# A change to a kernel

A Trainium2 kernel in Tile for eight cores. Each change is traced through the code before it is run; then its result is given, and at the end why.

## The inputs

From the reference program:

~~~python
D_MODEL = 1024
BATCH = 1
SEQ = 512
DEPTH = 2
GRID_W = 64
CTX_LEN = 256
N_MIXERS = 2
HGRN_HEAD_DIM = 128
HGRN_HEADS = D_MODEL // HGRN_HEAD_DIM
CHUNK = 64
CONV_WIDTH = 3
D_FF = 4 * D_MODEL
N_REC_LAYERS = (DEPTH + N_MIXERS - 1) // N_MIXERS
N_CONV_LAYERS = DEPTH // N_MIXERS
EPS = 1e-6
kernel_name = 'hybrid_hgrn2_shortconv_dit'
_first_inputs = setup_float32
_narrow_inputs = setup_float32
_drawn_inputs = setup_float32
def setup_float32(seed: int = 0) -> dict:
    key = jax.random.key(0)
    ks = jax.random.split(key, 19)
    nrm = jax.random.normal
    f32 = jnp.float32
    d = D_MODEL
    return {
        'x': nrm(ks[0], (BATCH, SEQ, d), f32),
        'c': nrm(ks[1], (BATCH, d), f32),
        'ctx': nrm(ks[2], (BATCH, CTX_LEN, d), f32),
        'c_ctx': nrm(ks[3], (d,), f32),
        'ada_w': nrm(ks[4], (DEPTH, d, 6 * d), f32) * (0.5 * d ** -0.5),
        'ada_b': 0.02 * nrm(ks[5], (DEPTH, 6 * d), f32),
        'norm1': 1.0 + 0.02 * nrm(ks[6], (DEPTH, d), f32),
        'norm2': 1.0 + 0.02 * nrm(ks[7], (DEPTH, d), f32),
        'norm_f': 1.0 + 0.02 * nrm(ks[8], (d,), f32),
        'mlp_w1': nrm(ks[9], (DEPTH, d, D_FF), f32) * d ** -0.5,
        'mlp_w2': nrm(ks[10], (DEPTH, D_FF, d), f32) * D_FF ** -0.5,
        'hgrn_w_in': nrm(ks[11], (N_REC_LAYERS, d, 5 * d), f32) * d ** -0.5,
        'hgrn_lb': nrm(ks[12], (2, N_REC_LAYERS, d), f32),
        'hgrn_gnorm': 1.0 + 0.02 * nrm(ks[13], (N_REC_LAYERS, d), f32),
        'hgrn_w_out': nrm(ks[14], (N_REC_LAYERS, d, d), f32) * d ** -0.5,
        'conv_w_in': nrm(ks[15], (N_CONV_LAYERS, d, 3 * d), f32) * d ** -0.5,
        'conv_w': nrm(ks[16], (N_CONV_LAYERS, CONV_WIDTH, d), f32) * CONV_WIDTH ** -0.5,
        'conv_b': 0.02 * nrm(ks[17], (N_CONV_LAYERS, d), f32),
        'conv_w_out': nrm(ks[18], (N_CONV_LAYERS, d, d), f32) * d ** -0.5,
    }
def setup_float32(seed=0):
    import zlib
    import numpy as np
    out = dict(_first_inputs(seed))
    spreads = {}
    factors = {}
    for name, (base, spread) in spreads.items():
        noise = np.random.default_rng([zlib.crc32(name.encode()), seed]).standard_normal(out[name].shape)
        drawn = base * np.exp(spread * noise) if base else spread * noise
        out[name] = __import__('jax').numpy.asarray(drawn.astype(out[name].dtype))
    for name, factor in factors.items():
        out[name] = (out[name] * factor).astype(out[name].dtype)
    return out
def setup_float32(seed=0):
    out = dict(_narrow_inputs(seed))
    wider = {'ctx': 12.0,
     'c_ctx': 12.0,
     'norm1': 5.23,
     'norm2': 4.9,
     'norm_f': 3.4,
     'hgrn_gnorm': 12.0,
     'conv_b': 11.34}
    for name, times in wider.items():
        mean = out[name].mean()
        out[name] = (mean + times * (out[name] - mean)).astype(out[name].dtype)
    return out
def setup_float32(seed=0):
    import zlib
    import numpy as np
    out = dict(_drawn_inputs(seed))
    spreads = {}
    factors = {}
    for name, (base, spread) in spreads.items():
        noise = np.random.default_rng([zlib.crc32(name.encode()), seed]).standard_normal(out[name].shape)
        drawn = base * np.exp(spread * noise) if base else spread * noise
        out[name] = __import__('jax').numpy.asarray(drawn.astype(out[name].dtype))
    for name, factor in factors.items():
        out[name] = (out[name] * factor).astype(out[name].dtype)
    return out
def setup_inputs():
    return {k: jnp.asarray(v).astype(jnp.bfloat16) for k, v in setup_float32(0).items()}
~~~

## The kernel

This version passes the check below. Parts that the changes do not touch are left out, as marked.

~~~python
import ml_dtypes
import numpy as np
from concourse import bass, mybir
ALL = ("core_a", "core_b", "hbm")
AF = mybir.ActivationFunctionType
ALU = mybir.AluOpType
BF = mybir.dt.bfloat16
F32 = mybir.dt.float32
I32 = mybir.dt.int32
GROUPS = [list(range(8))]
EPS = 1e-6
STREAMS = ((0, 128), (128, 256), (384, 128))
def constants():
    t, u = np.arange(128)[:, None], np.arange(128)[None, :]
    h = 64 * (u // 64)
    mats = [
        t == u,
        t <= u, t >= u,
        1.0 * (t <= u) - (t <= h + 31), 1.0 * (t >= u) - (t >= h + 32),
        t > u, t < u,
        np.ones((128, 128)),
    ]
    return np.concatenate([np.asarray(m, np.float32) for m in mats], axis=1).astype(ml_dtypes.bfloat16)
def input_shard_spec():
    return {}
def kernel(tc, ins, outs):
# ... lines 27 to 29 left out
    own = bass.ds(pid * 128, 128)
    def gate(dma, on):
        tc.add_manual_dep(
            dma.ins, on.ins.name,
            mybir.DependencyInfo(mybir.DependencyClass.Sync, mybir.DependencyReason.DATA),
            reason="load order",
        )
    with tc.sbuf_pool(name="w", bufs=1) as wp, \
            tc.psum_pool(name="ps", bufs=8) as pp:
        def psum(name, dt=F32, shape=(128, 512)):
            return pp.tile(list(shape), dt, name=name, tag="ps")
        ga_cm = tc.sbuf_pool(name="gla", bufs=1)
        ap = ga_cm.__enter__()
        xt = ap.tile([128, 6, 1024], BF, name="xt")
        xsrc = ins["x"][0].rearrange("(t p) d -> p t d", p=128)
        csrc = ins["ctx"][0].rearrange("(t p) d -> p t d", p=128)
        ada0 = wp.tile([128, 8, 256], BF, name="ada0")
        cst = wp.tile([128, 8, 128], BF, name="cst")
        cc = wp.tile([128, 2, 8], BF, name="cc")
# ... lines 49 to 55 left out
        ident, ones = cst[:, 0, :], cst[:, 7, :]
        RC, RD, RM = (cst[:, 1, :], cst[:, 2, :]), (cst[:, 3, :], cst[:, 4, :]), (cst[:, 5, :], cst[:, 6, :])
        vec = wp.tile([128, 40], BF, name="vec")
        vf = wp.tile([128, 40], F32, name="vf")
# ... lines 60 to 63 left out
        epst = wp.tile([128, 1], F32, name="epst")
        nc.vector.memset(epst[:], EPS)
        zer = wp.tile([128, 64], BF, name="zer")
        nc.vector.memset(zer[:], 0.0)
        cxs = []
        for s, (lo, T) in enumerate(STREAMS):
            cxs.append(wp.tile([128, T // 64, 66], BF, name=f"cx{s}"))
            nc.gpsimd.memset(cxs[s][:], 0.0)
        scs, q1z = [], []
        for d in range(2):
            sc = wp.tile([128, 4, 128], BF, name=f"scs{d}")
            nc.gpsimd.memset(sc[:], 0.0)
            scs.append(sc)
            qz = wp.tile([128, 8, 64], BF, name=f"q1z{d}")
            nc.gpsimd.memset(qz[:], 0.0)
            q1z.append(qz)
        order_cm = tc.manual_schedule(engines={mybir.EngineType.PE})
        order_cm.__enter__()
        hand = tc.manual_schedule(engines={mybir.EngineType.Activation, mybir.EngineType.DVE})
        hand.__enter__()
        ss = wp.tile([128, 6], F32, name="ss")
        rst = wp.tile([128, 6], F32, name="rst")
        hT = ap.tile([128, 8, 768], BF, name="hT")
        def squares(t, act):
            junk = ap.tile([128, 1024], BF, name="junk", bufs=2)
            if act:
                nc.scalar.activation(junk[:], xt[:, t, :], AF.Square, accum_out=ss[:, t:t + 1])
            else:
                nc.vector.scalar_tensor_tensor(out=junk[:], in0=xt[:, t, :], scalar=1.0, in1=xt[:, t, :],
                                               op0=ALU.mult, op1=ALU.mult, accum_out=ss[:, t:t + 1])
        squares(1, False)
        sil_e = wp.tile([128, 16], F32, name="sil_e")
        sil_l = wp.tile([128, 16], F32, name="sil_l")
# ... lines 97 to 99 left out
        sil = wp.tile([128, 8, 2], BF, name="sil")
        nc.vector.tensor_tensor(out=sil[:].rearrange("p k w -> p w k"), in0=cc[:],
                                in1=sil_e[:].rearrange("p (w k) -> p w k", w=2), op=ALU.mult)
        nc.vector.tensor_copy(vf[:, 0:2], vec[:, 0:2])
        def rms(i):
            sl = slice(2 * i, 2 * i + 2)
            nc.scalar.activation(rst[:, sl], ss[:, sl], AF.Ln, scale=1.0 / 1024, bias=epst[:])
            nc.scalar.activation(rst[:, sl], rst[:, sl], AF.Exp, scale=-0.5)
            for t in range(2 * i, 2 * i + 2):
                nc.vector.tensor_scalar(out=xt[:, t, :], in0=xt[:, t, :], scalar1=rst[:, t:t + 1], scalar2=None, op0=ALU.mult)
        def turned(i):
            pts = [psum("pt", dt=BF, shape=(128, 4, 256)) for _ in range(2)]
            for dt in range(8):
                for t in range(2):
                    nc.tensor.transpose(pts[dt // 4][:, dt % 4, 128 * t:128 * t + 128], xt[:, 2 * i + t, 128 * dt:128 * dt + 128], ident)
            return pts
        def modulated(i, pts):
            for dt in range(8):
                o, src, w = hT[:, dt, 256 * i:256 * i + 256], pts[dt // 4][:, dt % 4, :], i // 2
                if dt < 4:
                    nc.scalar.activation(o, src, AF.Identity, scale=am[:, dt, w:w + 1], bias=all1t[:, dt, w:w + 1])
                else:
                    nc.vector.tensor_scalar(out=o, in0=src, scalar1=am[:, dt, w:w + 1], scalar2=all1t[:, dt, w:w + 1],
                                            op0=ALU.mult, op1=ALU.add)
# ... lines 124 to 127 left out
        own1 = wp.tile([128, 2, 2], F32, name="own1")
        own1_i = nc.vector.tensor_tensor(out=own1[:], in0=psa[:], in1=vf[:, 0:2].unsqueeze(2).broadcast_to([128, 2, 2]), op=ALU.add)
        all1 = wp.tile([128, 8, 4], F32, name="all1")
        with tc.collective(replica_groups=GROUPS, shared_outs=[all1[:]], sems=1) as col:
            inc = col.remote_dma_broadcast_einops(all1[:], own1[:].rearrange("p a b -> p (a b)"), remote_sem=col.sems[0], repeat="R p f -> S p R f")
            col.wait_inc(col.sems[0], inc, acquire=[all1[:]])
        all1t = all1[:].rearrange("p r (j w) -> p (r j) w", w=2)
        squares(0, True)
        rms(0)
        pt0 = turned(0)
        squares(2, True)
        squares(3, False)
        am = wp.tile([128, 8, 2], F32, name="am")
        nc.vector.scalar_tensor_tensor(out=am[:], in0=all1t[:, 8:16, :], scalar=1.0,
                                       in1=vec[:, 32:40].unsqueeze(2).broadcast_to([128, 8, 2]), op0=ALU.add, op1=ALU.mult)
        rms(1)
        pt1 = turned(1)
        modulated(0, pt0)
        squares(4, True)
        squares(5, False)
        rms(2)
        pt2 = turned(2)
        modulated(1, pt1)
        modulated(2, pt2)
        hand.__exit__(None, None, None)
        win = wp.tile([128, 8, 5, 128], BF, name="win")
        wsrc = ins["hgrn_w_in"][0].rearrange("(k p) (j n) -> p k j n", p=128, j=5)
        for j in (0, 1, 3, 2, 4):
            gate(nc.sync.dma_start(out=win[:, :, j, :], in_=wsrc[:, :, j, own]), own1_i)
        with nc.allow_non_contiguous_dma("per-partition parameters"):
            for o, i in (
                (vec[:, 2:6], ins["ada_b"][0][bass.ds(pid * 512 + 2048, 512)].rearrange("(j p) -> p j", p=128)),
                (vec[:, 6:12], ins["ada_b"][1][bass.ds(pid * 768, 768)].rearrange("(j p) -> p j", p=128)),
                (vec[:, 12:14].unsqueeze(2), ins["norm1"].rearrange("l (r p) -> p l r", p=128)[:, :, bass.ds(pid, 1)]),
                (vec[:, 14:16].unsqueeze(2), ins["norm2"].rearrange("l (r p) -> p l r", p=128)[:, :, bass.ds(pid, 1)]),
                (vec[:, 16:19].unsqueeze(2), ins["conv_w"][0].rearrange("l (r p) -> p l r", p=128)[:, :, bass.ds(pid, 1)]),
                (vec[:, 19:20], ins["conv_b"][0].rearrange("(r p) -> p r", p=128)[:, bass.ds(pid, 1)]),
                (vec[:, 20:21], ins["hgrn_gnorm"][0].rearrange("(r p) -> p r", p=128)[:, bass.ds(pid, 1)]),
                (vec[:, 21:22], ins["norm_f"].rearrange("(r p) -> p r", p=128)[:, bass.ds(pid, 1)]),
            ):
                nc.sync.dma_start(out=o, in_=i)
        nc.gpsimd.tensor_copy(vf[:, 2:22], vec[:, 2:22])
        adaR = [wp.tile([128, 8, 512], BF, name="adaR0"), wp.tile([128, 8, 768], BF, name="adaR1")]
# ... lines 171 to 176 left out
        taps = wp.tile([128, 3, 128], BF, name="taps")
        for j in range(3):
            nc.gpsimd.tensor_scalar(out=taps[:, j, :], in0=ident, scalar1=vf[:, 16 + j:17 + j], scalar2=None, op0=ALU.mult)
        xo = wp.tile([128, 4, 128], BF, name="xo")
        nc.sync.dma_start(out=xo[:], in_=xsrc[:, :, own])
        held = {}
        def load(name, shape, pairs):
            tl = wp.tile(shape, BF, name=name)
            held[name] = [nc.sync.dma_start(out=o, in_=i) for o, i in pairs(tl)]
            return tl
        wo = load("wo", [128, 8, 128], lambda tl: [(tl[:], ins["hgrn_w_out"][0].rearrange("(k p) n -> p k n", p=128)[:, :, own])])
        def load_mlp(l):
            w1 = load(f"w1_{l}", [128, 8, 512], lambda tl: [
                (tl[:, 4 * i:4 * i + 4, :], ins["mlp_w1"][l].rearrange("(k p) n -> p k n", p=128)[:, 4 * i:4 * i + 4, bass.ds(pid * 512, 512)])
                for i in range(2)])
            w2 = load(f"w2_{l}", [128, 4, 1024], lambda tl: [
                (tl[:, 2 * i:2 * i + 2, :], ins["mlp_w2"][l][bass.ds(pid * 512, 512), :].rearrange("(k p) n -> p k n", p=128)[:, 2 * i:2 * i + 2, :])
                for i in range(2)])
            return w1, w2
        mlp_w = [load_mlp(0)]
        cin = load("cin", [128, 8, 3, 128], lambda tl: [
            (tl[:, :, j, :], ins["conv_w_in"][0].rearrange("(k p) (j n) -> p k j n", p=128, j=3)[:, :, j, own]) for j in range(3)])
        cwo = load("cwo", [128, 8, 128], lambda tl: [(tl[:], ins["conv_w_out"][0].rearrange("(k p) n -> p k n", p=128)[:, :, own])])
        mlp_w.append(load_mlp(1))
        gn = ap.tile([128, 6, 2, 128], BF, name="gn")
        kk = ap.tile([128, 6, 2, 128], BF, name="kk")
        for i in range(3):
            pz = psum("pz", shape=(128, 2, 256))
            for t in range(2):
                tok = slice(256 * i + 128 * t, 256 * i + 128 * t + 128)
                for k in range(8):
                    nc.tensor.matmul(pz[:, t, :], lhsT=hT[:, k, tok], rhs=win[:, k, 0:2, :].rearrange("p j n -> p (j n)"), start=k == 0, stop=k == 7)
            e = ap.tile([128, 2, 256], F32, name="ze", bufs=2)
            nc.scalar.activation(e[:], pz[:], AF.Exp, scale=-1.0)
            g = gn[:, 2 * i:2 * i + 2, :, :].rearrange("p t d n -> p t (d n)")
            nc.scalar.activation(g, e[:], AF.Ln, bias=1.0)
            nc.scalar.activation(e[:], g, AF.Exp, scale=-1.0)
            nc.vector.tensor_scalar(out=kk[:, 2 * i:2 * i + 2, :, :].rearrange("p t d n -> p t (d n)"), in0=e[:],
                                    scalar1=-1.0, scalar2=1.0, op0=ALU.mult, op1=ALU.add)
        def swish(j, name):
            px = psum(name + "x")
            for k in range(8):
                nc.tensor.matmul(px[:], lhsT=win[:, k, j, :], rhs=hT[:, k, 0:512], start=k == 0, stop=k == 7)
            e = ap.tile([128, 512], F32, name=name + "e")
            nc.scalar.activation(e[:], px[:], AF.Exp, scale=-1.0)
            nc.scalar.activation(e[:], e[:], AF.Ln, bias=1.0)
            s = ap.tile([128, 512], BF, name=name + "s")
            nc.scalar.activation(s[:], e[:], AF.Exp, scale=-1.0)
            return px, s
        def swished(px, s, name):
            o = ap.tile([128, 512], BF, name=name + "o")
            nc.vector.tensor_tensor(out=o[:], in0=px[:], in1=s[:], op=ALU.mult)
            return o
        qs = swished(*swish(3, "q"), "q")
        EARLY, LATE = (0, 64), (64, 0)
        ORDER = ([0, 1, 2, 3], [3, 2, 1, 0])
        def decays(d):
# ... lines 234 to 245 left out
            A1 = ap.tile([128, 4, 128], BF, name=f"A1{d}")
            A2 = ap.tile([128, 4, 128], BF, name=f"A2{d}")
            Aq = ap.tile([128, 4, 128], BF, name=f"Aq{d}")
            Ak = ap.tile([128, 4, 128], BF, name=f"Ak{d}")
# ... lines 250 to 253 left out
            dec = ap.tile([128, 2, 4], F32, name=f"dec{d}")
# ... lines 255 to 258 left out
            k1 = ap.tile([128, 4, 128], BF, name=f"k1{d}")
            nc.vector.tensor_tensor(out=k1[:], in0=pkt[:], in1=A2[:], op=ALU.mult)
            ko = ap.tile([128, 4, 64], BF, name=f"ko{d}")
            nc.vector.tensor_tensor(out=ko[:], in0=k1[:, :, early:early + 64], in1=dec[:, 1, :].unsqueeze(2).broadcast_to([128, 4, 64]), op=ALU.mult)
            k2 = ap.tile([128, 4, 128], BF, name=f"k2{d}")
            nc.vector.tensor_tensor(out=k2[:], in0=kk[:, 0:4, d, :], in1=Ak[:], op=ALU.mult)
            q3 = qs[:].rearrange("p (t s) -> p t s", s=128)
            q1 = ap.tile([128, 4, 128], BF, name=f"q1{d}")
# ... lines 267 to 269 left out
            q2 = ap.tile([128, 4, 128], BF, name=f"q2{d}")
# ... lines 271 to 278 left out
        Ec = ap.tile([128, 2, 2, 128], BF, name="Ec")
        nc.scalar.activation(Ec[:], pec[:], AF.Exp, scale=-1.0)
        k2c = ap.tile([128, 2, 2, 128], BF, name="k2c")
        nc.vector.tensor_tensor(out=k2c[:], in0=Ec[:], in1=kk[:, 4:6, :, :].rearrange("p t d n -> p d t n"), op=ALU.mult)
        vT = ap.tile([128, 6, 128], BF, name="vT")
        def values(tiles, name):
            pv = psum(name, shape=(128, len(tiles), 128))
            for i, t in enumerate(tiles):
                for k in range(8):
                    nc.tensor.matmul(pv[:, i, :], lhsT=hT[:, k, 128 * t:128 * t + 128], rhs=win[:, k, 2, :], start=k == 0, stop=k == 7)
            nc.vector.tensor_copy(vT[:, tiles[0]:tiles[-1] + 1, :], pv[:])
# ... lines 290 to 293 left out
        own2 = wp.tile([128, 4], F32, name="own2"), wp.tile([128, 6], F32, name="own2b")
        all2 = wp.tile([128, 8, 4], F32, name="all2"), wp.tile([128, 8, 6], F32, name="all2b")
        fab = [t[:].rearrange("p r j -> p (r j)") for t in all2]
        mods = wp.tile([128, 10], F32, name="mods")
        scl = wp.tile([128, 3], F32, name="scl")
        shf = wp.tile([128, 3, 8], BF, name="shf")
        g2s = wp.tile([128, 2], BF, name="g2s")
        def ada_rest(l):
            n = (4, 6)[l]
            psr = psum(f"psr{l}", shape=(128, n))
            for j in range(n):
                for k in range(8):
                    nc.tensor.matmul(psr[:, j:j + 1], lhsT=adaR[l][:, k, 128 * j:128 * j + 128], rhs=sil[:, k, 0:1], start=k == 0, stop=k == 7)
            r = nc.vector.tensor_tensor(out=own2[l][:], in0=psr[:], in1=vf[:, 2 + 4 * l:6 + 6 * l], op=ALU.add)
            with tc.collective(replica_groups=GROUPS, shared_outs=[all2[l][:]], sems=1) as col:
                inc = col.remote_dma_broadcast_einops(all2[l][:], own2[l][:], remote_sem=col.sems[0], repeat="R p f -> S p R f")
                col.wait_inc(col.sems[0], inc, acquire=[all2[l][:]])
            return r
        def modulations(l):
            nc.vector.tensor_copy(mods[:, 4 * l:4 + 6 * l].unsqueeze(2), fab[l].rearrange("p (j r) -> p j r", r=8)[:, :, bass.ds(pid, 1)])
            for i, j, n in ((0, 2, 14),) if l == 0 else ((1, 5, 13), (2, 8, 15)):
                nc.vector.tensor_scalar(out=scl[:, i:i + 1], in0=mods[:, j:j + 1], scalar1=1.0, scalar2=vf[:, n:n + 1], op0=ALU.add, op1=ALU.mult)
            for i, lo in ((0, 8),) if l == 0 else ((1, 0), (2, 24)):
                nc.vector.tensor_copy(shf[:, i, :], fab[l][:, lo:lo + 8])
            if l == 1:
                nc.vector.tensor_copy(g2s[:, 0:1], mods[:, 9:10])
                nc.vector.tensor_tensor(out=g2s[:, 1:2], in0=mods[:, 9:10], in1=g2s[:, 0:1], op=ALU.subtract)
        def shift_bias(i, w, n, name):
            pb = psum(name, shape=(128, n))
            for j in range(n):
                for k in range(8):
                    nc.tensor.matmul(pb[:, j:j + 1], lhsT=w(k, j), rhs=shf[:, i, k:k + 1], start=k == 0, stop=k == 7)
            b = wp.tile([128, n], F32, name=name + "b")
            nc.vector.tensor_copy(b[:], pb[:])
            return b
        def fill(n):
            pf = psum("fill")
            for _ in range(n):
                nc.tensor.matmul(pf[:], lhsT=ident, rhs=cst[:, 0:4, :].rearrange("p a b -> p (a b)"), start=True, stop=True)
        brow, bias_ps = [None, None], [None, None]
        def mlp_bias(l, ks=range(8)):
            if ks[0] == 0:
                bias_ps[l] = psum("pb", shape=(1, 512))
            for k in ks:
                nc.tensor.matmul(bias_ps[l][:], lhsT=shf[:, 2 * l, k:k + 1], rhs=mlp_w[l][0][:, k, :], start=k == 0, stop=k == 7)
            if ks[-1] == 7:
                brow[l] = wp.tile([1, 512], BF, name=f"brow{l}")
                nc.scalar.activation(brow[l][:], bias_ps[l][:], AF.Copy)
        dve = tc.manual_schedule(engines={mybir.EngineType.DVE})
        dve.__enter__()
        gate(held["w2_0"][0], ada_rest(0))
        gpart = swish(4, "g")
        Sbs, Ss, pus = [], [], []
        for d in range(2):
# ... lines 348 to 350 left out
            for i in range(3):
                t = ORDER[d][i]
                nc.tensor.matmul(pu[:, 1 + i, :], lhsT=dk[d][3][:, t, :], rhs=vT[:, t, :], start=True, stop=True)
            S = ap.tile([128, 4, 128], F32, name=f"S{d}")
            nc.scalar.activation(S[:, 0, :], pu[:, 0, :], AF.Copy)
            Ss.append(S)
            pus.append(pu)
# ... lines 358 to 362 left out
        for d in range(2):
            Sb = ap.tile([128, 4, 128], BF, name=f"Sb{d}")
            nc.gpsimd.tensor_copy(Sb[:], Ss[d][:])
            Sbs.append(Sb)
        for d in range(2):
# ... lines 368 to 370 left out
            for t in range(4):
                for half in range(2):
                    for b in range(2):
                        r = 64 * half + 32 * b
                        cs = slice(64 * half, 64 * half + 64)
                        rhs = q1[:, t, cs] if b == d else q1z[d][:, 2 * t + half, :]
                        nc.tensor.matmul(psc[r:r + 32, t, cs], lhsT=k1[:, t, r:r + 32], rhs=rhs, start=True, stop=True, tile_position=(0, r))
                es, ls = slice(early, early + 64), slice(late, late + 64)
                nc.tensor.matmul(psc[es, t, ls], lhsT=ko[:, t, :], rhs=q1[:, t, ls], start=True, stop=True, tile_position=(0, early))
                nc.tensor.matmul(psc[ls, t, es], lhsT=k1[:, t, ls], rhs=zer[:], start=True, stop=True, tile_position=(0, late))
            nc.vector.copy_predicated(out=scs[d][:], mask=RC[d].bitcast(mybir.dt.uint16).unsqueeze(1).broadcast_to([128, 4, 128]), data=psc[:])
        xT = wp.tile([128, 512], F32, name="xT")
        pxo = psum("pxo", dt=BF, shape=(128, 512))
        for t in range(4):
            nc.tensor.transpose(pxo[:, 128 * t:128 * t + 128], xo[:, t, :], ident)
        nc.scalar.activation(xT[:], pxo[:], AF.Copy)
        ada_rest(1)
        gs = swished(*gpart, "g")
        modulations(0)
        pos = [psum(f"po{s}", shape=(128, T)) for s, (lo, T) in enumerate(STREAMS)]
        chunk = [(s, slice(u, u + 128)) for s, (lo, T) in enumerate(STREAMS) for u in range(0, T, 128)]
        for d in range(2):
            for t, (s, cols) in enumerate(chunk):
                nc.tensor.matmul(pos[s][:, cols], lhsT=vT[:, t, :], rhs=scs[d][:, t, :], start=d == 0 and cols.start == 0, stop=False, skip_group_check=True)
        for t, (s, cols) in enumerate(chunk):
            for d in range(2):
                nc.tensor.matmul(pos[s][:, cols], lhsT=Sbs[d][:, ORDER[d].index(t), :], rhs=dk[d][5][:, t, :], start=False, stop=d == 1, skip_group_check=True)
        ob = wp.tile([128, 512], BF, name="ob")
        for s, (lo, T) in enumerate(STREAMS):
            sl = slice(lo, lo + T)
            osq = ap.tile([128, T], BF, name=f"osq{s}")
            nc.scalar.activation(osq[:], pos[s][:], AF.Square)
            pm = psum("pm", shape=(128, T))
            nc.tensor.matmul(pm[:], lhsT=ones, rhs=osq[:], start=True, stop=True)
            og = ap.tile([128, T], F32, name=f"og{s}")
            nc.vector.scalar_tensor_tensor(out=og[:], in0=pos[s][:], scalar=vf[:, 20:21], in1=gs[:, sl], op0=ALU.mult, op1=ALU.mult)
            ors = ap.tile([128, T], F32, name=f"ors{s}")
            nc.scalar.activation(ors[:], pm[:], AF.Ln, scale=1.0 / 128, bias=epst[:])
            nc.scalar.activation(ors[:], ors[:], AF.Exp, scale=-0.5)
            nc.vector.tensor_tensor(out=ob[:, sl], in0=og[:], in1=ors[:], op=ALU.mult)
        modulations(1)
        dve.__exit__(None, None, None)
        mlp_bias(0, range(0, 5))
        ga_cm.__exit__(None, None, None)
        st_cm = tc.sbuf_pool(name="streams", bufs=1, reuse_waits="tile")
        ap = st_cm.__enter__()
        class Stream:
            def __init__(self, s, lo, T):
                self.s, self.lo, self.T, self.TT, self.G, self.cx = s, lo, T, T // 128, 256 // T, cxs[s]
            def tile(self, shape, dt, name, tag=None):
                return (wp if tag == "full1" else ap).tile(shape, dt, name=f"{name}_{self.s}", tag=f"{tag or name}_{self.s}")
        def exchange(st, pairs, form):
            with tc.collective(replica_groups=GROUPS, shared_outs=[d for d, _, _ in pairs], sems=len(pairs), stream=f"s{st.s}") as col:
                incs = [col.remote_dma_broadcast_einops(d, src, remote_sem=col.sems[i], **{form: pat}) for i, (d, src, pat) in enumerate(pairs)]
                for i, (d, _, _) in enumerate(pairs):
                    col.wait_inc(col.sems[i], incs[i], acquire=[d])
        def gather(st, name, src, tag):
            full = st.tile([128, 8, st.T], BF, name, tag)
            exchange(st, [(full[:], src, "R p f -> S p R f")], "repeat")
            return full
        def linear(ps, w, src):
            n = len(src)
            for k in range(n):
                nc.tensor.matmul(ps, lhsT=w(k), rhs=src[k], start=k == 0, stop=k == n - 1)
        def as_row(cols, name):
            pw = psum(name + "p", shape=(128, 128))
            for i in range(len(cols)):
                nc.tensor.matmul(pw[:], lhsT=cols[i].broadcast_to([128, 128]), rhs=ident, start=i == 0, stop=i == len(cols) - 1)
            row = wp.tile([128, 128], F32, name=name)
            nc.scalar.activation(row[:], pw[:], AF.Copy)
            return row
        def mean_sq(st, cols=128):
            pr = psum("pr", shape=(cols, st.T))
            for i in range(2):
                nc.tensor.matmul(pr[:], lhsT=ones[0:8, 0:cols], rhs=st.allp[:, i * st.T:i * st.T + st.T], start=i == 0, stop=i == 1)
            L = ap.tile([128, st.T], F32, name=f"lnms{st.T}", bufs=2)
            nc.scalar.activation(L[0:cols, :], pr[:], AF.Ln, scale=1.0 / 1024, bias=epst[0:cols, :])
            return L
        def norm_scale(st, i):
            st.hb = st.tile([128, st.T], BF, "hb")
            nc.vector.tensor_scalar(out=st.hb[:], in0=st.x[:], scalar1=scl[:, i:i + 1], scalar2=None, op0=ALU.mult)
            st.sq = st.tile([128, st.T], BF, "sq")
            nc.scalar.activation(st.sq[:], st.x[:], AF.Square)
        def norm_gather(st, i):
            T = st.T
            pss = psum("pss", shape=(1, T))
            nc.tensor.matmul(pss[:], lhsT=ones[:, 0:1], rhs=st.sq[:], start=True, stop=True)
            part = st.tile([1, 2, T], BF, "sspart")
            nc.scalar.activation(part[:, 0, :], pss[:], AF.Copy)
            nc.vector.tensor_tensor(out=part[:, 1, :], in0=pss[:], in1=part[:, 0, :], op=ALU.subtract)
            st.full = st.tile([128, 8, T], BF, f"n{i}", f"full{i % 2}")
            st.allp = st.tile([8, 2 * T], BF, f"n{i}p")
            exchange(st, [(st.full[:], st.hb[:], "R p f -> S p R f"),
                          (st.allp[:], part[:].rearrange("p a t -> p (a t)"), "R p f -> S (R p) f")], "repeat")
        def mlp_up(st, l, lo=0, hi=4):
            T, G, w1 = st.T, st.G, mlp_w[l][0]
            if lo == 0:
                st.hid = st.tile([128, 4, T], BF, "hid")
                L = mean_sq(st, 128 if l == 0 else 1)
                st.srow = st.tile([1, T], BF, "srow")
                nc.scalar.activation(st.srow[:], L[0:1, :], AF.Exp, scale=0.5)
                if l == 0:
                    st.g2r = st.tile([128, T], F32, "g2r")
                    nc.scalar.activation(st.g2r[:], L[:], AF.Exp, scale=-1.0)
                    r = nc.vector.tensor_scalar(out=st.g2r[:], in0=st.g2r[:], scalar1=mods[:, 3:4], scalar2=None, op0=ALU.mult)
                    if st.s < 2:
                        gate(held[("cwo", "w2_1")[st.s]][0], r)
            def finish(ph, f0):
                for g in range(G):
                    nc.tensor.matmul(ph[:, g, :], lhsT=brow[l][:, 128 * (f0 + g):128 * (f0 + g) + 128], rhs=st.srow[:],
                                     start=False, stop=True, skip_group_check=True)
                u = ap.tile([128, G, T], BF, name=f"u{T}", bufs=3)
                nc.scalar.activation(u[:], ph[:], AF.Relu)
                st.last_hid = nc.vector.tensor_tensor(out=st.hid[:, f0:f0 + G, :], in0=u[:], in1=u[:], op=ALU.mult)
            last = None
            for f0 in range(lo, hi, G):
                ph = psum("ph", shape=(128, G, T))
                for g in range(G):
                    f = f0 + g
                    for k in range(8):
                        nc.tensor.matmul(ph[:, g, :], lhsT=w1[:, k, 128 * f:128 * f + 128], rhs=st.full[:, k, :],
                                         start=k == 0 and g == 0, stop=False, skip_group_check=True)
                if last is not None:
                    finish(*last)
                last = (ph, f0)
            finish(*last)
        def mlp_down(st, lo=0, hi=8):
            T, G, w2, hid = st.T, st.G, mlp_w[0][1], st.hid
            if lo == 0:
                st.part = st.tile([128, 8, T], BF, "part")
            step = 4 if lo == 0 and hi >= 4 else G
            d0 = lo
            while d0 < hi:
                n = max(min(step, hi - d0), G)
                pys = [psum("py", shape=(128, G, T)) for _ in range(n // G)]
                for ks in ((0, 1, 2), (3,)):
                    for i in range(n):
                        dt = d0 + i
                        for k in ks:
                            nc.tensor.matmul(pys[i // G][:, i % G, :], lhsT=w2[:, k, 128 * dt:128 * dt + 128], rhs=hid[:, k, :],
                                             start=k == 0 and i % G == 0, stop=k == 3, skip_group_check=True)
                for i, py in enumerate(pys):
                    o = st.part[:, d0 + i * G:d0 + i * G + G, :]
                    if i % 2 == (d0 // G % 2 if n == G else 0):
                        nc.scalar.activation(o, py[:], AF.Copy)
                    else:
                        nc.vector.tensor_copy(o, py[:])
                d0 += n
            if hi == 8:
                send_parts(st)
        def send_parts(st):
            st.recv = st.tile([128, 8, st.T], BF, "recv")
            exchange(st, [(st.recv[:], st.part[:], "R p S f -> S p R f")], "rearrange")
        def mlp_last(st, ts):
            w2, hid = mlp_w[1][1], st.hid
            if ts[0] == 0:
                st.part = st.tile([128, 8, st.T], BF, "part")
                pc = psum("pcol", shape=(128, st.TT))
                for t in range(st.TT):
                    for i in range(2):
                        nc.tensor.matmul(pc[:, t:t + 1], lhsT=st.allp[:, i * st.T + 128 * t:i * st.T + 128 * t + 128], rhs=ones[0:8, 0:1], start=i == 0, stop=i == 1)
                st.r2 = st.tile([128, st.TT], F32, "r2")
                nc.scalar.activation(st.r2[:], pc[:], AF.Ln, scale=1.0 / 1024, bias=epst[:])
                nc.scalar.activation(st.r2[:], st.r2[:], AF.Exp, scale=-1.0)
            part = st.part[:].rearrange("p r (t n) -> p r t n", n=128)
            for t in ts:
                pys = [psum("pyl", shape=(128, 4, 128)) for _ in range(2)]
                for ks in ((0, 1, 2), (3,)):
                    for h in range(2):
                        for k in ks:
                            nc.tensor.matmul(pys[h][:].rearrange("p r n -> p (r n)"), lhsT=hid[:, k, 128 * t:128 * t + 128],
                                             rhs=w2[:, k, 512 * h:512 * h + 512], start=k == 0, stop=k == 3)
                nc.scalar.activation(part[:, 0:4, t, :], pys[0][:], AF.Copy)
                nc.vector.tensor_copy(part[:, 4:8, t, :], pys[1][:])
            if ts[-1] == st.TT - 1:
                send_parts(st)
        def residual(st, ps, g, name):
            n = st.tile([128, st.T], F32, name)
            nc.vector.scalar_tensor_tensor(out=n[:], in0=ps, scalar=g, in1=st.x[:], op0=ALU.mult, op1=ALU.add)
            st.x = n
        def wout(st):
            py = psum("pyo", shape=(128, st.T))
            linear(py[:], lambda k: wo[:, k, :], [st.of[:, k, :] for k in range(8)])
            st.x = xT[:, st.lo:st.lo + st.T]
            residual(st, py[:], mods[:, 0:1], "x1")
            norm_scale(st, 0)
        def reduced(st):
            px = psum("px", shape=(128, st.T))
            linear(px[:], lambda k: ident, [st.recv[:, k, :] for k in range(8)])
            n = st.tile([128, st.T], F32, "x2")
            nc.vector.tensor_tensor(out=n[:], in0=px[:], in1=st.g2r[:], op=ALU.mult)
            nc.vector.tensor_tensor(out=n[:], in0=n[:], in1=st.x[:], op=ALU.add)
            st.x = n
            norm_scale(st, 1)
        def conv(st):
            T = st.T
            L = mean_sq(st)
            r = ap.tile([128, T], F32, name=f"r{T}", bufs=2)
            nc.scalar.activation(r[:], L[:], AF.Exp, scale=-0.5)
            us = [None] * 3
            for j in (2, 1, 0):
                pj = psum("pj", shape=(128, T))
                linear(pj[:], lambda k: cin[:, k, j, :], [st.full[:, k, :] for k in range(8)])
                us[j] = ap.tile([128, T], F32, name=f"cu{j}{T}")
                nc.vector.tensor_tensor(out=us[j][:], in0=pj[:], in1=r[:], op=ALU.mult)
            for j in (2, 0):
                nc.scalar.activation(us[j][:], us[j][:], AF.Identity, bias=bcv[:, j:j + 1])
            R = T // 64
            v3 = lambda t: t.rearrange("p (r w) -> p r w", w=64)
            cx = st.cx
            nc.vector.scalar_tensor_tensor(out=cx[:, :, 1:65], in0=v3(us[1][:]), scalar=bcv[:, 1:2], in1=v3(us[2][:]), op0=ALU.add, op1=ALU.mult)
            py = psum("pcv", shape=(128, R, 64))
            for j in range(3):
                nc.tensor.matmul(py[:], lhsT=taps[:, j, :], rhs=cx[:, :, j:j + 64], start=j == 0, stop=j == 2)
            z = st.tile([128, T], BF, "cz")
            nc.vector.scalar_tensor_tensor(out=v3(z[:]), in0=py[:], scalar=vf[:, 19:20], in1=v3(us[0][:]), op0=ALU.add, op1=ALU.mult)
            st.zf = gather(st, "zf", z[:], "full2")
        def conv_out(st):
            py = psum("pyo", shape=(128, st.T))
            linear(py[:], lambda k: cwo[:, k, :], [st.zf[:, k, :] for k in range(8)])
            residual(st, py[:], mods[:, 6:7], "x3")
            norm_scale(st, 2)
            st.x3 = st.tile([128, 2, st.T], BF, "x3b")
            nc.scalar.activation(st.x3[:, 0, :], st.x[:], AF.Copy)
            nc.vector.tensor_tensor(out=st.x3[:, 1, :], in0=st.x[:], in1=st.x3[:, 0, :], op=ALU.subtract)
        def turn(st):
            p3 = psum("p3", shape=(128, st.TT, 128))
            for t in range(st.TT):
                for i in range(2):
                    nc.tensor.matmul(p3[:, t, :], lhsT=st.x3[:, i, 128 * t:128 * t + 128], rhs=ident, start=i == 0, stop=i == 1)
            st.x3T = st.tile([128, st.TT, 128], F32, "x3T")
            nc.scalar.activation(st.x3T[:], p3[:], AF.Copy)
        def fin(st):
            TT = st.TT
            px = psum("pxl", shape=(128, TT, 128))
            linear(px[:].rearrange("p t n -> p (t n)"), lambda k: ident, [st.recv[:, k, :] for k in range(8)])
            x4 = st.tile([128, TT, 128], F32, "x4")
            for t in range(TT):
                nc.vector.scalar_tensor_tensor(out=x4[:, t, :], in0=px[:, t, :], scalar=st.r2[:, t:t + 1], in1=g2row[:], op0=ALU.mult, op1=ALU.mult)
            nc.vector.tensor_tensor(out=x4[:], in0=x4[:], in1=st.x3T[:], op=ALU.add)
            y = st.tile([128, TT, 65], F32, "y")
            for t in range(TT):
                junk = ap.tile([128, 128], F32, name="junk4", bufs=2)
                nc.scalar.activation(junk[:], x4[:, t, :], AF.Square, accum_out=y[:, t, 64:65])
            nc.vector.tensor_tensor(out=y[:, :, 0:64].bitcast(BF), in0=x4[:], in1=nfrow[:].unsqueeze(1).broadcast_to([128, TT, 128]), op=ALU.mult)
            full = st.tile([128, 8, TT, 65], F32, "yfull")
            exchange(st, [(full[:].rearrange("p r t n -> p r (t n)"), y[:].rearrange("p t n -> p (t n)"), "R p f -> S p R f")], "repeat")
            sst = st.tile([128, TT], F32, "sst")
            nc.vector.tensor_reduce(out=sst[:], in_=full[:, :, :, 64:65].rearrange("p r t o -> p t (r o)"), axis=mybir.AxisListType.X, op=ALU.add)
            nc.scalar.activation(sst[:], sst[:], AF.Ln, scale=1.0 / 1024, bias=epst[:])
            nc.scalar.activation(sst[:], sst[:], AF.Exp, scale=-0.5)
            res = st.tile([128, TT, 8, 128], BF, "res")
            for t in range(TT):
                src = full[:, :, t, 0:64].bitcast(BF)
                nc.scalar.activation(res[:, t, 0:3, :], src[:, 0:3, :], AF.Copy, scale=sst[:, t:t + 1])
                nc.vector.tensor_scalar(out=res[:, t, 3:8, :], in0=src[:, 3:8, :], scalar1=sst[:, t:t + 1], scalar2=None, op0=ALU.mult)
                nc.sync.dma_start(out=out[0, st.lo + 128 * t:st.lo + 128 * t + 128, :], in_=res[:, t, :, :].rearrange("p r f -> p (r f)"))
        a, b, c = (Stream(i, *v) for i, v in enumerate(STREAMS))
        with tc.high_priority():
            for st in (a, b, c):
                st.of = gather(st, "of", ob[:, st.lo:st.lo + st.T], "full1")
        wout(a)
        mlp_bias(0, range(5, 8))
        wout(b)
        norm_gather(a, 0)
        wout(c)
        norm_gather(b, 0)
        fill(3)
        mlp_up(a, 0)
        norm_gather(c, 0)
        mlp_down(a)
        g2row = as_row([g2s[:, 0:1], g2s[:, 1:2]], "g2row")
        nfrow = as_row([vec[:, 21:22]], "nfrow")
        mlp_up(b, 0)
        bcv = shift_bias(1, lambda k, j: cin[:, k, j, :], 3, "bcv")
        reduced(a)
        mlp_down(b, 0, 4)
        norm_gather(a, 1)
        mlp_down(b, 4, 6)
        conv(a)
        mlp_down(b, 6, 8)
        mlp_up(c, 0)
        fill(2)
        conv_out(a)
        reduced(b)
        mlp_down(c, 0, 4)
        norm_gather(a, 2)
        norm_gather(b, 1)
        mlp_down(c, 4, 8)
        mlp_bias(1)
        conv(b)
        mlp_up(a, 1)
        reduced(c)
        turn(a)
        mlp_last(a, [0])
        norm_gather(c, 1)
        conv_out(b)
        fill(2)
        conv(c)
        norm_gather(b, 2)
        fin(a)
        fill(2)
        mlp_up(b, 1)
        conv_out(c)
        turn(b)
        mlp_last(b, [0])
        norm_gather(c, 2)
        mlp_last(b, [1])
        mlp_up(c, 1)
        turn(c)
        mlp_last(c, [0])
        fin(b)
        fill(2)
        fin(c)
        order_cm.__exit__(None, None, None)
        st_cm.__exit__(None, None, None)
~~~

## The check

Each version is built for the chip and then run in the instruction-level simulator with its race detector on. The run must end, and the outputs must be finite and agree with the reference within bounds. A version can fail by a data race, a semaphore race, a deadlock, NaN or inf, wrong values, a read of memory that it has not written, or a refusal by the build. The simulator fills memory that was never written with NaN and refuses most reads of bytes that still belong to an earlier tile. Tile gives a tile its slot at its first write; tiles of one tag take their slots in the order in which the code first writes them, while other ready work may be reordered; a deadlock over slots is found when the kernel is built. The race detector takes semaphore waits and drains, with what follows from them, as order. Queue order serves between TensorE's matmuls and transposes, except in the row-tile case below; on another engine it does not order a compute instruction's write after an earlier compute instruction's read, whatever the distance. It also counts as data races, when nothing orders them, two engines on one PSUM bank and 32-partition quadrant, reads included; two matmuls from different row tiles of one tiling mode into one bank and quadrant; and two Pool instructions in which different Q7 cores both read or both write the same 16 partitions, the cores being counted from each operand's start partition. A wait on an engine's compute instruction covers its earlier compute instructions. Most reads of SBUF or PSUM bytes last written under another tensor's name are refused, padding included.

## Change 1, to the kernel above

~~~diff
--- before.py
+++ after.py
@@ -79,6 +79,8 @@
             q1z.append(qz)
         order_cm = tc.manual_schedule(engines={mybir.EngineType.PE})
         order_cm.__enter__()
+        win = wp.tile([128, 8, 5, 128], BF, name="win")
+        wsrc = ins["hgrn_w_in"][0].rearrange("(k p) (j n) -> p k j n", p=128, j=5)
         hand = tc.manual_schedule(engines={mybir.EngineType.Activation, mybir.EngineType.DVE})
         hand.__enter__()
         ss = wp.tile([128, 6], F32, name="ss")
@@ -101,6 +103,13 @@
         nc.vector.tensor_tensor(out=sil[:].rearrange("p k w -> p w k"), in0=cc[:],
                                 in1=sil_e[:].rearrange("p (w k) -> p w k", w=2), op=ALU.mult)
         nc.vector.tensor_copy(vf[:, 0:2], vec[:, 0:2])
+        def project(i):
+            pz = psum("pz", shape=(128, 2, 256))
+            for t in range(2):
+                tok = slice(256 * i + 128 * t, 256 * i + 128 * t + 128)
+                for k in range(8):
+                    nc.tensor.matmul(pz[:, t, :], lhsT=hT[:, k, tok], rhs=win[:, k, 0:2, :].rearrange("p j n -> p (j n)"), start=k == 0, stop=k == 7)
+            return pz
         def rms(i):
             sl = slice(2 * i, 2 * i + 2)
             nc.scalar.activation(rst[:, sl], ss[:, sl], AF.Ln, scale=1.0 / 1024, bias=epst[:])
@@ -143,6 +152,7 @@
         rms(1)
         pt1 = turned(1)
         modulated(0, pt0)
+        pz0 = project(0)
         squares(4, True)
         squares(5, False)
         rms(2)
@@ -150,8 +160,6 @@
         modulated(1, pt1)
         modulated(2, pt2)
         hand.__exit__(None, None, None)
-        win = wp.tile([128, 8, 5, 128], BF, name="win")
-        wsrc = ins["hgrn_w_in"][0].rearrange("(k p) (j n) -> p k j n", p=128, j=5)
         for j in (0, 1, 3, 2, 4):
             gate(nc.sync.dma_start(out=win[:, :, j, :], in_=wsrc[:, :, j, own]), own1_i)
         with nc.allow_non_contiguous_dma("per-partition parameters"):
@@ -201,11 +209,7 @@
         gn = ap.tile([128, 6, 2, 128], BF, name="gn")
         kk = ap.tile([128, 6, 2, 128], BF, name="kk")
         for i in range(3):
-            pz = psum("pz", shape=(128, 2, 256))
-            for t in range(2):
-                tok = slice(256 * i + 128 * t, 256 * i + 128 * t + 128)
-                for k in range(8):
-                    nc.tensor.matmul(pz[:, t, :], lhsT=hT[:, k, tok], rhs=win[:, k, 0:2, :].rearrange("p j n -> p (j n)"), start=k == 0, stop=k == 7)
+            pz = pz0 if i == 0 else project(i)
             e = ap.tile([128, 2, 256], F32, name="ze", bufs=2)
             nc.scalar.activation(e[:], pz[:], AF.Exp, scale=-1.0)
             g = gn[:, 2 * i:2 * i + 2, :, :].rearrange("p t d n -> p t (d n)")
@@ -341,7 +345,6 @@
                 nc.scalar.activation(brow[l][:], bias_ps[l][:], AF.Copy)
         dve = tc.manual_schedule(engines={mybir.EngineType.DVE})
         dve.__enter__()
-        gate(held["w2_0"][0], ada_rest(0))
         gpart = swish(4, "g")
         Sbs, Ss, pus = [], [], []
         for d in range(2):
@@ -384,9 +387,8 @@
         for t in range(4):
             nc.tensor.transpose(pxo[:, 128 * t:128 * t + 128], xo[:, t, :], ident)
         nc.scalar.activation(xT[:], pxo[:], AF.Copy)
-        ada_rest(1)
+        ada_rest(0)
         gs = swished(*gpart, "g")
-        modulations(0)
         pos = [psum(f"po{s}", shape=(128, T)) for s, (lo, T) in enumerate(STREAMS)]
         chunk = [(s, slice(u, u + 128)) for s, (lo, T) in enumerate(STREAMS) for u in range(0, T, 128)]
         for d in range(2):
@@ -408,7 +410,7 @@
             nc.scalar.activation(ors[:], pm[:], AF.Ln, scale=1.0 / 128, bias=epst[:])
             nc.scalar.activation(ors[:], ors[:], AF.Exp, scale=-0.5)
             nc.vector.tensor_tensor(out=ob[:, sl], in0=og[:], in1=ors[:], op=ALU.mult)
-        modulations(1)
+        modulations(0)
         dve.__exit__(None, None, None)
         mlp_bias(0, range(0, 5))
         ga_cm.__exit__(None, None, None)
@@ -441,8 +443,7 @@
             return row
         def mean_sq(st, cols=128):
             pr = psum("pr", shape=(cols, st.T))
-            for i in range(2):
-                nc.tensor.matmul(pr[:], lhsT=ones[0:8, 0:cols], rhs=st.allp[:, i * st.T:i * st.T + st.T], start=i == 0, stop=i == 1)
+            nc.tensor.matmul(pr[:], lhsT=ones[0:8, 0:cols], rhs=st.allp[:], start=True, stop=True)
             L = ap.tile([128, st.T], F32, name=f"lnms{st.T}", bufs=2)
             nc.scalar.activation(L[0:cols, :], pr[:], AF.Ln, scale=1.0 / 1024, bias=epst[0:cols, :])
             return L
@@ -455,13 +456,12 @@
             T = st.T
             pss = psum("pss", shape=(1, T))
             nc.tensor.matmul(pss[:], lhsT=ones[:, 0:1], rhs=st.sq[:], start=True, stop=True)
-            part = st.tile([1, 2, T], BF, "sspart")
-            nc.scalar.activation(part[:, 0, :], pss[:], AF.Copy)
-            nc.vector.tensor_tensor(out=part[:, 1, :], in0=pss[:], in1=part[:, 0, :], op=ALU.subtract)
+            part = st.tile([1, T], BF, "sspart")
+            nc.scalar.activation(part[:], pss[:], AF.Copy)
             st.full = st.tile([128, 8, T], BF, f"n{i}", f"full{i % 2}")
-            st.allp = st.tile([8, 2 * T], BF, f"n{i}p")
+            st.allp = st.tile([8, T], BF, f"n{i}p")
             exchange(st, [(st.full[:], st.hb[:], "R p f -> S p R f"),
-                          (st.allp[:], part[:].rearrange("p a t -> p (a t)"), "R p f -> S (R p) f")], "repeat")
+                          (st.allp[:], part[:], "R p f -> S (R p) f")], "repeat")
         def mlp_up(st, l, lo=0, hi=4):
             T, G, w1 = st.T, st.G, mlp_w[l][0]
             if lo == 0:
@@ -474,7 +474,7 @@
                     nc.scalar.activation(st.g2r[:], L[:], AF.Exp, scale=-1.0)
                     r = nc.vector.tensor_scalar(out=st.g2r[:], in0=st.g2r[:], scalar1=mods[:, 3:4], scalar2=None, op0=ALU.mult)
                     if st.s < 2:
-                        gate(held[("cwo", "w2_1")[st.s]][0], r)
+                        gate(held[("cin", "cwo")[st.s]][0], r)
             def finish(ph, f0):
                 for g in range(G):
                     nc.tensor.matmul(ph[:, g, :], lhsT=brow[l][:, 128 * (f0 + g):128 * (f0 + g) + 128], rhs=st.srow[:],
@@ -521,14 +521,13 @@
         def send_parts(st):
             st.recv = st.tile([128, 8, st.T], BF, "recv")
             exchange(st, [(st.recv[:], st.part[:], "R p S f -> S p R f")], "rearrange")
-        def mlp_last(st, ts):
+        def mlp_last(st, ts, between=None):
             w2, hid = mlp_w[1][1], st.hid
             if ts[0] == 0:
                 st.part = st.tile([128, 8, st.T], BF, "part")
                 pc = psum("pcol", shape=(128, st.TT))
                 for t in range(st.TT):
-                    for i in range(2):
-                        nc.tensor.matmul(pc[:, t:t + 1], lhsT=st.allp[:, i * st.T + 128 * t:i * st.T + 128 * t + 128], rhs=ones[0:8, 0:1], start=i == 0, stop=i == 1)
+                    nc.tensor.matmul(pc[:, t:t + 1], lhsT=st.allp[:, 128 * t:128 * t + 128], rhs=ones[0:8, 0:1], start=True, stop=True)
                 st.r2 = st.tile([128, st.TT], F32, "r2")
                 nc.scalar.activation(st.r2[:], pc[:], AF.Ln, scale=1.0 / 1024, bias=epst[:])
                 nc.scalar.activation(st.r2[:], st.r2[:], AF.Exp, scale=-1.0)
@@ -536,6 +535,8 @@
             for t in ts:
                 pys = [psum("pyl", shape=(128, 4, 128)) for _ in range(2)]
                 for ks in ((0, 1, 2), (3,)):
+                    if between and ks[0] == 3:
+                        between()
                     for h in range(2):
                         for k in ks:
                             nc.tensor.matmul(pys[h][:].rearrange("p r n -> p (r n)"), lhsT=hid[:, k, 128 * t:128 * t + 128],
@@ -562,13 +563,15 @@
             nc.vector.tensor_tensor(out=n[:], in0=n[:], in1=st.x[:], op=ALU.add)
             st.x = n
             norm_scale(st, 1)
-        def conv(st):
+        def conv(st, before_last=None, before_taps=None):
             T = st.T
             L = mean_sq(st)
             r = ap.tile([128, T], F32, name=f"r{T}", bufs=2)
             nc.scalar.activation(r[:], L[:], AF.Exp, scale=-0.5)
             us = [None] * 3
             for j in (2, 1, 0):
+                if j == 0 and before_last:
+                    before_last()
                 pj = psum("pj", shape=(128, T))
                 linear(pj[:], lambda k: cin[:, k, j, :], [st.full[:, k, :] for k in range(8)])
                 us[j] = ap.tile([128, T], F32, name=f"cu{j}{T}")
@@ -578,7 +581,11 @@
             R = T // 64
             v3 = lambda t: t.rearrange("p (r w) -> p r w", w=64)
             cx = st.cx
-            nc.vector.scalar_tensor_tensor(out=cx[:, :, 1:65], in0=v3(us[1][:]), scalar=bcv[:, 1:2], in1=v3(us[2][:]), op0=ALU.add, op1=ALU.mult)
+            r2 = nc.vector.scalar_tensor_tensor(out=cx[:, :, 1:65], in0=v3(us[1][:]), scalar=bcv[:, 1:2], in1=v3(us[2][:]), op0=ALU.add, op1=ALU.mult)
+            if st.s == 0:
+                gate(held["w2_1"][0], r2)
+            if before_taps:
+                before_taps()
             py = psum("pcv", shape=(128, R, 64))
             for j in range(3):
                 nc.tensor.matmul(py[:], lhsT=taps[:, j, :], rhs=cx[:, :, j:j + 64], start=j == 0, stop=j == 2)
@@ -630,56 +637,54 @@
             for st in (a, b, c):
                 st.of = gather(st, "of", ob[:, st.lo:st.lo + st.T], "full1")
         wout(a)
-        mlp_bias(0, range(5, 8))
+        ada_rest(1)
+        modulations(1)
         wout(b)
         norm_gather(a, 0)
         wout(c)
         norm_gather(b, 0)
-        fill(3)
+        mlp_bias(0, range(5, 8))
         mlp_up(a, 0)
         norm_gather(c, 0)
-        mlp_down(a)
         g2row = as_row([g2s[:, 0:1], g2s[:, 1:2]], "g2row")
         nfrow = as_row([vec[:, 21:22]], "nfrow")
+        mlp_down(a)
         mlp_up(b, 0)
         bcv = shift_bias(1, lambda k, j: cin[:, k, j, :], 3, "bcv")
         reduced(a)
         mlp_down(b, 0, 4)
         norm_gather(a, 1)
         mlp_down(b, 4, 6)
-        conv(a)
+        conv(a, None, lambda: mlp_bias(1, range(0, 2)))
         mlp_down(b, 6, 8)
         mlp_up(c, 0)
-        fill(2)
+        mlp_bias(1, range(2, 4))
+        reduced(b)
         conv_out(a)
-        reduced(b)
         mlp_down(c, 0, 4)
+        norm_gather(b, 1)
+        mlp_bias(1, range(4, 6))
         norm_gather(a, 2)
-        norm_gather(b, 1)
         mlp_down(c, 4, 8)
-        mlp_bias(1)
+        mlp_bias(1, range(6, 8))
         conv(b)
         mlp_up(a, 1)
         reduced(c)
         turn(a)
-        mlp_last(a, [0])
-        norm_gather(c, 1)
+        mlp_last(a, [0], lambda: norm_gather(c, 1))
         conv_out(b)
-        fill(2)
-        conv(c)
-        norm_gather(b, 2)
+        conv(c, lambda: norm_gather(b, 2))
         fin(a)
-        fill(2)
+        fill(1)
         mlp_up(b, 1)
         conv_out(c)
         turn(b)
-        mlp_last(b, [0])
-        norm_gather(c, 2)
+        mlp_last(b, [0], lambda: norm_gather(c, 2))
         mlp_last(b, [1])
         mlp_up(c, 1)
         turn(c)
+        fin(b)
         mlp_last(c, [0])
-        fin(b)
         fill(2)
         fin(c)
         order_cm.__exit__(None, None, None)
~~~

### Trace

1. The hunks, in order:
 - `win = wp.tile(...)` and `wsrc` move up, ahead of the `hand` block.
 - The first projection becomes `project(i)`, with PSUM tag `ps`.
 - `pz0 = project(0)` is called after `modulated(0, pt0)`.
 - The old `win` creation is removed. The five DMAs into it keep their place, after `hand.__exit__`.
 - The loop uses `pz0` for i=0 and `project(i)` for i=1 and 2.
 - `ada_rest(0)` loses its gate on `w2_0` and moves to the place of `ada_rest(1)`. `modulations(0)` moves to the place of `modulations(1)`.
 - `allp` and `part` lose their residual half, becoming [8, T] and [1, T].
 - The gates become `cin` and `cwo` on g2r, and `w2_1` on conv(a).
 - `mlp_last` and `conv` take callbacks.
 - The schedule is reordered: `ada_rest(1)` and `modulations(1)` come after `wout(a)`, and `mlp_bias` is split into pieces.

2. The early projection. The operands are `lhsT=hT[:, k, tok]` and `rhs=win[:, k, 0:2, :]`. For i=0, t=0, k=0 the matmul reads hT[:, 0, 0:128] and win[:, 0, 0:2, :], which is 256 bf16 columns per partition. The last trip, t=1 and k=7, reads hT[:, 7, 128:256] and win[:, 7, 0:2, :]. `modulated(0, pt0)` writes hT columns 0:256 for all eight dt just before, so the left operand has its writer.

3. Who writes win before this read? The printed writers are `gate(nc.sync.dma_start(out=win[:, :, j, :], in_=wsrc[:, :, j, own]), own1_i)` for j in (0, 1, 3, 2, 4). In the text they stand after `squares(4, True)`, `rms(2)`, `modulated(2, pt2)` and `hand.__exit__`. `project(0)` is called before all of these, right after `modulated(0, pt0)`. Moving the `wp.tile` call writes no bytes. A tile gets its slot only at its first write, and that write is the j=0 DMA.

4. Could another line close this? Tile derives its dependencies from the access history in the order in which the code issues instructions. At the sixteen matmuls of `project(0)`, win has no earlier write. No read-after-write edge to the DMA can therefore arise. The later DMA gets a write-after-read edge instead, so it is placed behind the matmuls. The gate on `own1_i` only delays the DMA after an earlier DVE add; it does not bring it before the PE.

5. Could an omitted section write win? The omitted lines between the new creation of `win` and the call are those near `sil_l` (97 to 99 in the old numbering) and 124 to 127. The diff adds nothing in them. In the old text `win` was created only after both, so neither could have named it. The printed lines therefore show a read of 2 x 128 columns for each of eight k, on all partitions, with no writer. The matmuls cannot be moved behind the loads either, because of that write-after-read edge. The read meets unwritten memory, or a tile without a slot, on every schedule.

6. PSUM slots around `pz0`. The tag `ps` has eight one-bank slots. pt0 and pt1 hold two each, pz0 takes one and pt2 two more, which is seven, and pt0 is read out by `modulated(0)`. The shape (128, 2, 256) in F32 is 2048 bytes, one bank. The two t groups each use start=True on k=0; the t=0 group has ended when t=1 starts, and clearing bits leaves its data, as the Trainium skill's PSUM page states. No fault arises here.

7. `ada_rest(0)` and `modulations(0)`. The first use of mods outside `modulations(0)` is `mods[:, 0:1]` in `wout(a)`, after `modulations(0)`. `mlp_bias(0, range(0, 5))` reads `shf[:, 0, k]`, written by the copy for i=0 in `modulations(0)`. This closes.

8. `modulations(1)` now follows `wout(a)`. Its results are scl 1 and 2, shf 1 and 2, mods 4:10 and g2s. Outside `modulations(1)` the first readers are `as_row([g2s...])`, `shift_bias(1, ...)`, `norm_scale(st, 1)` in `reduced(a)`, `mlp_bias(1, ...)`, and `conv_out(a)`, which reads mods[:, 6:7] and, in `norm_scale(st, 2)`, scl 2. All come later in the text. `mlp_up(a, 0)` uses mods[:, 3:4], from layer 0. This closes.

9. `allp` without its second half. `part` is [1, T], and the gather with "S (R p) f" gives [8, T]. `mean_sq` contracts eight partitions with `ones[0:8, 0:cols]`, and `pc` reads `allp[:, 128t:128t+128]`. The shapes agree. Each partial sum is rounded once to bf16, a relative error near 2^-9, and eight are added; the effect on a norm factor is small beside bf16 activations.

10. The gates. The sync loads stand in the code in the order wo, w1_0, w2_0, cin, cwo, w1_1, w2_1. The first cin load waits for g2r of stream a, which needs only `allp`; the first reader of cin, `shift_bias`, comes after. cwo waits for stream b's g2r, before `conv_out(a)`. The first w2_1 load waits for `r2` in conv(a). `mlp_bias(1, range(0, 2))` reads w1_1, queued ahead of w2_1, so that gate makes no circle.

11. Callbacks. `norm_gather(c, 1)` between the k passes of `mlp_last(a, [0])` reads `st.sq` from `reduced(c)`, earlier. `norm_gather(b, 2)` inside conv(c) follows `conv_out(b)`; `norm_gather(c, 2)` follows `conv_out(c)`. bias_ps[0] is complete in `mlp_bias(0, range(5, 8))` before `mlp_up(a, 0)` reads brow. bias_ps[1] holds one PSUM slot through the conv and down passes, where the widest tile set seen is four `py` tiles for stream b before conv(a). No cycle is visible.

12. Weighing. The remaining places close. `project(0)` reads win before any instruction writes it, and the write-after-read edge keeps the loads behind it, so this is certain on every schedule. The forecast is a refused read of unwritten memory. A refusal of the same read while building is the next possibility, and NaN carried out of the projection the third.

Verdict before the run: it reads memory that it has not written, or goes out of bounds (chance of passing: 3 in 100).

### Result

The version read memory that it had not written, or went out of bounds.

~~~text
concourse.bass_interp.WorkerFailure: Worker process crashed during simulation: 1 (exit code 1), 2 (exit code 1), 3 (exit code 1), 5 (exit code 1), 6 (exit code 1), 7 (exit code 1), 8 (exit code 1)
Worker 1 raised RuntimeError: Attempt to read data for sbuf tensor win_146 (id: 21) accessed memory that's uninitialized
(The other workers' errors are in this exception's `raised`, and on stderr.)
~~~

## Why change 1 failed

Another version passed the same check. Against the failing version:

~~~diff
--- before.py
+++ after.py
@@ -150,6 +150,8 @@
         nc.vector.scalar_tensor_tensor(out=am[:], in0=all1t[:, 8:16, :], scalar=1.0,
                                        in1=vec[:, 32:40].unsqueeze(2).broadcast_to([128, 8, 2]), op0=ALU.add, op1=ALU.mult)
         rms(1)
+        for j in (0, 1, 3, 2, 4):
+            gate(nc.sync.dma_start(out=win[:, :, j, :], in_=wsrc[:, :, j, own]), own1_i)
         pt1 = turned(1)
         modulated(0, pt0)
         pz0 = project(0)
@@ -160,8 +162,6 @@
         modulated(1, pt1)
         modulated(2, pt2)
         hand.__exit__(None, None, None)
-        for j in (0, 1, 3, 2, 4):
-            gate(nc.sync.dma_start(out=win[:, :, j, :], in_=wsrc[:, :, j, own]), own1_i)
         with nc.allow_non_contiguous_dma("per-partition parameters"):
             for o, i in (
                 (vec[:, 2:6], ins["ada_b"][0][bass.ds(pid * 512 + 2048, 512)].rearrange("(j p) -> p j", p=128)),
~~~

`pz0 = project(0)` issues sixteen matmuls with `rhs=win[:, k, 0:2, :]`. In the failing version the only printed lines that write `win` are the five `nc.sync.dma_start(out=win[:, :, j, :], ...)`, issued later, after `hand.__exit__`. Moving `win = wp.tile(...)` up writes nothing. Tile draws dependencies from the accesses already traced, so the matmuls get no wait on the loads, and the loads become writes that follow an earlier read. The tensor engine then reads bytes that the simulator still holds as unwritten: "sbuf tensor win_146 ... accessed memory that's uninitialized". The message names the tensor and not the reading instruction; `project(0)` is the only printed read of `win` issued before the loads, and the version that differs only in issuing them ahead of it passes.

The rule comes from the message and the stated check; the dependency tracking is Tile's.

The repair issues the same five loads after `rms(1)`, ahead of `project(0)`. The matmuls then depend on the j=0 and j=1 loads, which is a cure. In the kernel before the change, the loads preceded the projection loop.

A chip's output would be wrong too (not run): without that wait the matmuls would multiply whatever SBUF held, and the error would pass through `gn` and `kk`. The Trainium skill's architecture overview says that engines run in parallel and synchronize only through semaphores.

The trace in hindsight. Steps 3 and 4 decided it: creation of the tile is no write, and the loads stand after the first read. Step 5's exclusion of the left-out lines holds for the old text, where `win` was created after them; the message agrees with it.

Step 10 gives the held loads in their program order; the `win`, parameter and `xo` loads, which it does not list, come before them. It is false in saying that g2r of stream a "needs only `allp`": the instruction `r` that the gate names also multiplies by `mods[:, 3:4]`, which `modulations(0)` writes earlier. Step 11 sets the four `py` tiles of stream b beside `bias_ps[1]`, but that tile is first written inside `conv(a)`, after `mlp_down(b, 0, 4)` has used them. Nothing in the finding rests on either.

The result settles whether the build would refuse the read first: the program reached simulation. It leaves how the moved gates and callbacks of steps 7 to 11 behave in the simulator untested in this run; the other version passed with them.

To carry over. When a matmul is hoisted in a Tile kernel, check that the DMA filling its operand is issued earlier in the code too; hoisting only the `tile()` call supplies neither data nor a wait.
